# A change to a kernel

A Trainium2 kernel in Tile for eight cores. Each change is traced through the code before it is run; then its result is given, and at the end why.

## The inputs

From the reference program:

~~~python
D_MODEL = 1024
BATCH = 1
SEQ = 512
DEPTH = 1
GRID_W = 64
HEAD_DIM = 64
ATTN_HEADS = 8
ATTN_KV_HEADS = 2
ATTN_GROUP = ATTN_HEADS // ATTN_KV_HEADS
ROPE_THETA = 10000.0
Q_BLOCK = 128
HGRN_HEADS = 8
HGRN_KEY_DIM = 64
HGRN_VAL_DIM = 64
HGRN_CHUNK = 32
ATTN_WIDTH = ATTN_HEADS * HEAD_DIM
KV_WIDTH = ATTN_KV_HEADS * HEAD_DIM
HGRN_KW = HGRN_HEADS * HGRN_KEY_DIM
HGRN_VW = HGRN_HEADS * HGRN_VAL_DIM
D_FF = 2816
NORM_EPS = 1e-6
IN_SPLITS = (ATTN_WIDTH, KV_WIDTH, KV_WIDTH, HGRN_KW, HGRN_KW, HGRN_KW, HGRN_VW, HGRN_VW, D_MODEL, D_MODEL)
IN_WIDTH = 3 * KV_WIDTH + ATTN_WIDTH - KV_WIDTH + 3 * HGRN_KW + 2 * HGRN_VW + 2 * D_MODEL
kernel_name = "hybrid_gqa_axial_hgrn2_macaron"
_drawn_inputs = setup_float32
def setup_float32(seed: int = 0) -> dict:
    key = jax.random.key(0)
    ks = jax.random.split(key, 20)
    f32 = jnp.float32
    def w(k, shape, fan_in):
        return jax.random.normal(k, shape, f32) * (fan_in ** -0.5)
    def gain(k, shape):
        return 1.0 + 0.02 * jax.random.normal(k, shape, f32)
    return {
        "x": jax.random.normal(ks[0], (BATCH, SEQ, D_MODEL), f32),
        "ffn1_norm_g": gain(ks[1], (DEPTH, D_MODEL)),
        "ffn1_w_gate": w(ks[2], (DEPTH, D_MODEL, D_FF), D_MODEL),
        "ffn1_w_up": w(ks[3], (DEPTH, D_MODEL, D_FF), D_MODEL),
        "ffn1_w_down": w(ks[4], (DEPTH, D_FF, D_MODEL), D_FF),
        "mix_norm_g": gain(ks[5], (DEPTH, D_MODEL)),
        "w_in": w(ks[6], (DEPTH, D_MODEL, IN_WIDTH), D_MODEL),
        "q_norm_g": gain(ks[7], (DEPTH, HEAD_DIM)),
        "k_norm_g": gain(ks[8], (DEPTH, HEAD_DIM)),
        "hgrn_lb_logits": 0.1 * jax.random.normal(ks[9], (2, DEPTH + 1, HGRN_KW), f32),
        "hgrn_out_norm_g": gain(ks[10], (DEPTH, HGRN_VW)),
        "w_branch_attn": w(ks[11], (DEPTH, ATTN_WIDTH, D_MODEL), ATTN_WIDTH),
        "w_branch_hgrn": w(ks[12], (DEPTH, HGRN_VW, D_MODEL), HGRN_VW),
        "w_out": w(ks[13], (DEPTH, D_MODEL, D_MODEL), D_MODEL),
        "ffn2_norm_g": gain(ks[14], (DEPTH, D_MODEL)),
        "ffn2_w_gate": w(ks[15], (DEPTH, D_MODEL, D_FF), D_MODEL),
        "ffn2_w_up": w(ks[16], (DEPTH, D_MODEL, D_FF), D_MODEL),
        "ffn2_w_down": w(ks[17], (DEPTH, D_FF, D_MODEL), D_FF),
        "final_norm_g": gain(ks[18], (D_MODEL,)),
    }
def setup_float32(seed=0):
    import zlib
    import numpy as np
    out = dict(_drawn_inputs(seed))
    spreads = {}
    factors = {'ffn1_norm_g': 5.869,
     'mix_norm_g': 5.759,
     'q_norm_g': 8.0,
     'k_norm_g': 8.0,
     'hgrn_lb_logits': 8.0,
     'hgrn_out_norm_g': 8.0,
     'ffn2_norm_g': 7.548,
     'final_norm_g': 2.91}
    for name, (base, spread) in spreads.items():
        noise = np.random.default_rng([zlib.crc32(name.encode()), seed]).standard_normal(out[name].shape)
        drawn = base * np.exp(spread * noise) if base else spread * noise
        out[name] = __import__('jax').numpy.asarray(drawn.astype(out[name].dtype))
    for name, factor in factors.items():
        out[name] = (out[name] * factor).astype(out[name].dtype)
    return out
def setup_inputs():
    return {k: jnp.asarray(v).astype(jnp.bfloat16) for k, v in setup_float32(0).items()}
~~~

## The kernel

This version passes the check below. Parts that the changes do not touch are left out, as marked.

~~~python
import numpy as np
import ml_dtypes
import concourse.bass as bass
from concourse import mybir
from concourse.libnrt import PhysicalAddress, logical_to_physical_core_id, get_dma_mask_from_physical
BF = mybir.dt.bfloat16
F16 = mybir.dt.float16
F32 = mybir.dt.float32
AF = mybir.ActivationFunctionType
OP = mybir.AluOpType
AX = mybir.AxisListType
EPS = 1e-6
def input_shard_spec():
    w4 = ("core_b", "hbm")
    return {
        "x": (None, "core_a", None),
        "ffn1_w_gate": (None, None, w4), "ffn1_w_up": (None, None, w4), "ffn1_w_down": (None, w4, None),
        "ffn2_w_gate": (None, None, w4), "ffn2_w_up": (None, None, w4), "ffn2_w_down": (None, w4, None),
        "w_branch_attn": (None, None, "hbm"), "w_branch_hgrn": (None, None, "hbm"),
        "w_out": (None, "hbm", None),
        "hgrn_lb_logits": (None, None, "hbm"), "hgrn_out_norm_g": (None, "hbm"),
    }
# ... lines 23 to 27 left out
def count(arm, lg):
    base = arm.logical - arm.logical % 8
    ph = logical_to_physical_core_id(base + lg, arm.node_id_4)
    return bin(get_dma_mask_from_physical(ph, arm.pa.phys)).count("1")
# ... lines 32 to 45 left out
    mask = np.zeros((128, 2, 128), ml_dtypes.bfloat16)
# ... lines 47 to 54 left out
def kernel(tc, ins, outs):
    nc = tc.nc
    V, A, T, G, SP = nc.vector, nc.scalar, nc.tensor, nc.gpsimd, nc.sync
# ... lines 58 to 63 left out
    d_pair = nc.inline_tensor((np.tile(eye[:64, :64], (2, 2))).astype(np.float32), name="c_pair")
    d_rope = nc.inline_tensor(rope_consts(), name="c_rope")
    SYNC = mybir.DependencyInfo(mybir.DependencyClass.Sync, mybir.DependencyReason.DATA)
    with tc.sbuf_pool(name="w", bufs=1) as wp, tc.psum_pool(name="ps", bufs=5) as pp:
        def sb(shape, dt, name, tag=None):
            return wp.tile(shape, dt, name=name, tag=tag or name)
        def bank(name, dt=F32, hold=False):
            return pp.tile([128, 512] if dt == F32 else [128, 1024], dt, name=name, tag="hold" if hold else "bank", bufs=3 if hold else 5)
        gates = {}
        def load(out, in_, gate=None):
            d = SP.dma_start(out=out, in_=in_)
            if gate is not None:
                gates.setdefault(gate, []).append(d)
            return d
        def mark(gate, inst):
            for d in gates.pop(gate, ()):
                tc.add_manual_dep(d.ins, inst.ins.name, SYNC, reason="load window " + gate)
# ... lines 81 to 84 left out
        ident = sb([128, 128], BF, "ident")
        gain_r = sb([24, 128], BF, "gain_r")
        xin = sb([128, 2, 1024], BF, "xin", tag="b4")
# ... lines 88 to 94 left out
        A.dma_start(out=ident[:], in_=d_id[:, :])
# ... lines 96 to 135 left out
        msk = sb([128, 2, 128], BF, "msk")
# ... lines 137 to 142 left out
        wba = sb([128, 4, 512], BF, "wba")
        wbh = sb([128, 4, 512], BF, "wbh")
# ... lines 145 to 147 left out
        hng = sb([128, 256], BF, "hng")
# ... lines 149 to 166 left out
        for c in range(2):
            load(fng[64 * c:64 * c + 64, :], ins["final_norm_g"][512 * c:512 * c + 512].partition_broadcast(64), "g7")
        load(pairm[:], d_pair[:, :], "g7")
        r1 = sb([128, 3, 1024], BF, "r1")
        kv = sb([128, 4, 192], F16, "kv")
        rs = sb([128, 3, 2, 2, 66], BF, "rs")
        oa = sb([128, 4, 128], BF, "oa")
        oh = sb([128, 4, 128], BF, "oh")
        r2 = sb([128, 1024], BF, "r2")
        hxo = sb([128, 8, 128], BF, "hxo")
        ryo = sb([128, 8], F32, "ryo")
        x2r = sb([128, 512], BF, "x2r")
        r3 = sb([128, 4, 512], BF, "r3")
        outb = sb([128, 8, 512], BF, "outb")
        nhalf = sb([128, 8], F32, "nhalf")
        ones = sb([128, 128], F32, "ones")
        wu = sb([128, 512], BF, "wu", tag="ex")
        V.memset(wu[:], 0.0)
        G.memset(nhalf[:], -0.5)
        rc2 = sb([128, 3], F32, "rc2")
# ... lines 187 to 194 left out
        def rstd_of(ss, n, scale, name, eng=None):
            o = sb([128, n], F32, name)
            (eng or G).tensor_scalar(out=o[:], in0=ss, scalar1=scale, scalar2=EPS, op0=OP.mult, op1=OP.add)
            G.tensor_tensor(out=o[:], in0=o[:], in1=nhalf[:, 0:n], op=OP.pow)
            return o
        with tc.collective(replica_groups=[list(range(8))],
                           shared_outs=[r1[:], kv[:], rs[:], oa[:], oh[:], r2[:], hxo[:], ryo[:], x2r[:], r3[:], outb[:]], sems=19) as cc, \
                tc.manual_schedule(engines={mybir.EngineType.PE, mybir.EngineType.Activation, mybir.EngineType.DVE, mybir.EngineType.Pool}):
            sem = cc.sems
            POOL = [mybir.EngineType.Pool]
            LAG, NLOC = 3, 5
# ... lines 206 to 208 left out
            def switch(lag=LAG):
                idx = len(sent)
                sent.append({})
                lo, done[0] = done[0], max(done[0], idx - lag + 1)
                for arm in tc.SwitchCoreId(POOL, n=128):
                    key = (arm.logical, arm.pa.phys)
                    for i_ in range(lo, idx - lag + 1):
                        drain(arm, key, i_)
                    yield (arm, idx, key)
# ... lines 218 to 221 left out
            def send(ctx, lg, dst, src, s):
                arm, idx, key = ctx
                pa, mask = peer(arm, lg)
                cc.remote_dma(dst, src, remote_sem=s, pid=pa.pnc, routing_id=pa.rid, dma_engine_mask=mask, local_sem=local[idx % NLOC])
                n_, srcs = sent[idx].get(key, (0, []))
                sent[idx][key] = (n_ + bin(mask).count("1"), srcs + [src])
            def warm(n, name):
                b_ = bank(name, hold=True)
                for _ in range(n):
                    T.matmul(b_[:], lhsT=wu[:, 0:128], rhs=wu[:], start=True, stop=True)
            warm(9, "wua")
# ... lines 233 to 257 left out
            R = sb([128, 256], F32, "R")
# ... lines 259 to 298 left out
            p1 = sb([128, 2, 1024], BF, "p1", tag="a4")
            for j in range(2):
                for n in range(2):
                    bd = bank(f"bd{j}{n}", hold=True)
                    for m in range(6):
                        mw = 128 if m < 5 else 64
                        mm = T.matmul(bd[:], lhsT=hT[0:mw, m, 128 * j:128 * j + 128], rhs=d1[0:mw, m, 512 * n:512 * n + 512],
                                      start=(m == 0), stop=(m == 5))
                        if j == 1 and n == 0 and m == 0:
                            mark("g0", mm)
                    A.activation(p1[:, j, 512 * n:512 * n + 256], bd[:, 0:256], AF.Copy, scale=0.5)
                    V.tensor_scalar(out=p1[:, j, 512 * n + 256:512 * n + 512], in0=bd[:, 256:512], scalar1=0.5, scalar2=None, op0=OP.mult)
                    if j == 1:
                        for ctx in switch():
                            arm = ctx[0]
                            lg = arm.logical % 8
                            send(ctx, lg ^ 1, r1[:, 2, 512 * n:512 * n + 512], p1[:, 1, 512 * n:512 * n + 512], sem[1 + 11 * n])
                            cc.wait_inc(sem[1 + 11 * n], count(arm, lg ^ 1), acquire=[r1[:, 2, 512 * n:512 * n + 512]])
                if j == 0:
                    A.activation(lbt[:], lbd[:].rearrange("p a b -> p (a b)"), AF.Tanh, scale=0.5)
                    V.tensor_scalar(out=lbt[:], in0=lbt[:], scalar1=-0.25, scalar2=-0.25, op0=OP.mult, op1=OP.add)
                    for ctx in switch():
                        arm = ctx[0]
                        lg = arm.logical % 8
                        send(ctx, lg ^ 2, r1[:, lg & 1, :], p1[:, 0, :], sem[0])
                        send(ctx, lg ^ 3, r1[:, lg & 1, :], p1[:, 0, :], sem[0])
                        cc.wait_inc(sem[0], count(arm, lg ^ 2) + count(arm, lg ^ 3), acquire=[r1[:, 0:2, :]])
            def sum_exchange(srcs, gcol, name, gate=None, gate_at=0, halves=True):
                hx = sb([128, 8, 128], BF, name)
                bs = [bank(name + "a"), bank(name + "b")]
                bx = [bank(name + "c", hold=True), bank(name + "d", hold=True)]
                last = len(srcs) - 1
                for i, s_ in enumerate(srcs):
                    for q_ in range(2):
                        for k in range(4 * q_, 4 * q_ + 4):
                            mm = T.matmul(bs[q_][:, 128 * (k % 4):128 * (k % 4) + 128], lhsT=s_[:, 128 * k:128 * k + 128], rhs=ident[:],
                                          start=(i == 0 and k % 4 == 0), stop=(i == last), skip_group_check=True)
                            if gate and i == gate_at and k == 0:
                                mark(gate, mm)
                        if i == last and q_ == 0 and halves:
                            T.matmul(bx[0][:], lhsT=ident[:], rhs=s_[:, 0:512], start=False, stop=True, skip_group_check=True)
                    for q_ in range(2):
                        if not (i == last and q_ == 0 and halves):
                            T.matmul(bx[q_][:], lhsT=ident[:], rhs=s_[:, 512 * q_:512 * q_ + 512], start=(i == 0), stop=(i == last), skip_group_check=True)
                for q_ in range(2):
                    V.tensor_tensor(out=hx[:, 4 * q_:4 * q_ + 4, :], in0=bs[q_][:].rearrange("p (k t) -> p k t", k=4),
                                    in1=gains[:, gcol + 4 * q_:gcol + 4 * q_ + 4].unsqueeze(2).to_broadcast([128, 4, 128]), op=OP.mult)
                ss = sb([128, 2], F32, name + "ss")
                for q_ in range(2):
                    A.activation(junk[:, 512 * q_:512 * q_ + 512], bx[q_][:], AF.Square, accum_out=ss[:, q_:q_ + 1])
                rr_ = sb([128, 2], F32, name + "r")
                V.scalar_tensor_tensor(out=rr_[:], in0=ss[:, 0:1].to_broadcast([128, 2]), scalar=ss[:, 1:2], in1=rc2[:, 0:2], op0=OP.add, op1=OP.mult)
                V.tensor_tensor(out=rr_[:], in0=rr_[:], in1=re2[:, 0:2], op=OP.add)
                G.tensor_tensor(out=rr_[:], in0=rr_[:], in1=nhalf[:, 0:2], op=OP.pow)
                xb = sb([128, 1024], BF, name + "x", tag="j2" if name == "hx2" else name + "x")
                return hx, rr_, xb, bx
            hx1, rx2, x1, bx1 = sum_exchange([xin[:, 1, :], r1[:, 0, :], r1[:, 1, :], p1[:, 1, :], r1[:, 2, :]], 8, "hx1", "g1", 3)
            rx, rxh = rx2[:, 0:1], rx2[:, 1:2]
            def proj(o, w, b_, lo=0):
                for k in range(8):
                    mm = T.matmul(b_[:, lo:lo + w], lhsT=hx1[:, k, :], rhs=wslice(o, w)[:, k, :], start=(k == 0), stop=(k == 7))
                return mm
# ... lines 361 to 377 left out
            nrx = sb([128, 1], F32, "nrx")
# ... lines 379 to 386 left out
            ssq = sb([128, 4], F32, "ssq")
# ... lines 388 to 411 left out
            eQ = sb([128, 2, 2, 256], BF, "eQ")
# ... lines 413 to 418 left out
            sqq = sb([128, 4, 64], F32, "sqq", tag="sgx")
# ... lines 420 to 435 left out
            V.tensor_scalar(out=hi[:], in0=bhi[:, 0:256], scalar1=rx, scalar2=None, op0=OP.mult)
            rope(G, 2, 4, 1)
            G.tensor_tensor(out=qr[:], in0=ra[:, 2:6, :], in1=rb[:, 2:6, :], op=OP.add)
            k3 = sb([128, 512], BF, "k3", tag="kx")
            V.tensor_tensor(out=k3[:], in0=kb[:], in1=eT[:], op=OP.mult)
            def kmm(d, p):
                bk = bank(f"bk{d}{p}")
                mm = T.matmul(bk[:], lhsT=lf[:, 256 * d + 128 * p:256 * d + 128 * p + 128], rhs=hcs[:, d, 0:512], start=True, stop=True)
                A.activation(eK[:, d, p, :], bk[:], AF.Exp)
                return mm
# ... lines 446 to 481 left out
                T.transpose(pq[:, 128 * p:128 * p + 128], qr[:, 2 * p:2 * p + 2, :].rearrange("p a b -> p (a b)"), ident16[:])
            qT = sb([128, 2, 128], F16, "qT")
            V.tensor_copy(qT[:].rearrange("p a b -> p (a b)"), pq[:, 0:256])
            V.tensor_reduce(out=ssq[:], in_=sqq[:], axis=AX.X, op=OP.add)
            rq = rstd_of(ssq[:], 4, 1.0 / 64, "rq", V)
            mx = sb([128, 4], F32, "mx")
            nb = sb([128, 4], F32, "nb")
            sums = sb([128, 4], F32, "sums")
            rsum = sb([128, 4], F32, "rsum")
            qsc = sb([128, 4], F32, "qsc")
            P = sb([128, 4, 512], F16, "P", tag="a4")
            PT = sb([128, 4, 4, 128], F16, "PT", tag="b4")
            q12 = sb([128, 2, 2, 2, 128], BF, "q12", tag="q12x")
            kK = sb([128, 2, 2, 4, 128], BF, "kK", tag="g6")
            bg_ = bank("pg", hold=True)
            proj(1408, 256, bg_)
            def kq(d):
                for p in range(2):
                    V.tensor_tensor(out=kK[:, d, p], in0=eK[:, d, p, :].rearrange("q (n s) -> q n s", n=4),
                                    in1=qkT[:, 2 + 2 * d + p, :].unsqueeze(1).to_broadcast([128, 4, 128]), op=OP.mult)
                    G.tensor_tensor(out=q12[:, d, p], in0=eQ[:, d, p, :].rearrange("q (a t) -> q a t", a=2),
                                    in1=qkT[:, p, :].unsqueeze(1).to_broadcast([128, 2, 128]), op=OP.mult)
            V.tensor_scalar(out=qsc[:], in0=rq[:], scalar1=0.125, scalar2=None, op0=OP.mult)
            bsa = []
            def score(hd):
                e, p = hd % 2, hd // 2
                b_ = bank(f"sa{hd}")
                bsa.append(b_)
                T.matmul(b_[:], lhsT=qT[64 * e:64 * e + 64, p, :], rhs=kv[64 * e:64 * e + 64, :, 0:128], start=True, stop=True)
                V.tensor_reduce(out=mx[:, hd:hd + 1], in_=b_[:], axis=AX.X, op=OP.max)
                V.tensor_scalar(out=nb[:, hd:hd + 1], in0=mx[:, hd:hd + 1], scalar1=qsc[:, hd:hd + 1], scalar2=-1.0, op0=OP.mult, op1=OP.mult)
                A.activation(P[:, hd, :], b_[:], AF.Exp, scale=qsc[:, hd:hd + 1], bias=nb[:, hd:hd + 1], accum_out=sums[:, hd:hd + 1])
            kq(0)
            score(0)
            score(1)
            kq(1)
            bga = bank("pga", hold=True)
            proj(1664, 512, bga)
            score(2)
            score(3)
            sc = [bank("sce"), bank("sco")]
            for d in range(2):
                for p in range(2):
                    for n in range(4):
                        for e in range(2):
                            i = 2 * p + d
                            T.matmul(sc[e][:, 128 * i + 32 * n:128 * i + 32 * n + 32], lhsT=kK[64 * e:64 * e + 64, d, p, n, :],
                                     rhs=q12[64 * e:64 * e + 64, d, p, 0, 32 * n:32 * n + 32], start=True, stop=True)
            sT = sb([128, 2, 2, 2, 128], BF, "sT", tag="thx")
            def pt(pr):
                bt = bank(f"bt{pr}", F16)
                for i in range(8):
                    hd, j = 2 * pr + i // 4, i % 4
                    T.transpose(bt[:, 128 * i:128 * i + 128], P[:, hd, 128 * j:128 * j + 128], ident16[:])
                return bt
            bt0 = pt(0)
            A.activation(PT[:, 0:2].rearrange("q a b c -> q (a b c)"), bt0[:], AF.Copy)
            for e in range(2):
                V.scalar_tensor_tensor(out=sT[:, e].rearrange("q p d t -> q p (d t)"), in0=sc[e][:].rearrange("q (p x) -> q p x", p=2), scalar=1e30,
                                       in1=msk[:].rearrange("q d t -> q (d t)").unsqueeze(1).to_broadcast([128, 2, 256]), op0=OP.min, op1=OP.mult)
            st = sb([128, 2, 2, 64], F32, "st")
            S = sb([128, 2, 2, 64], BF, "S")
            def dec(i):
                return rs[:, i, :, :, 64:65].to_broadcast([128, 2, 2, 64])
            bt1 = pt(1)
            A.activation(PT[:, 2:3].rearrange("q a b c -> q (a b c)"), bt1[:, 0:512], AF.Copy)
            V.tensor_copy(PT[:, 3:4].rearrange("q a b c -> q (a b c)"), bt1[:, 512:1024])
            A.preload_act_table_set("silu_and_others")
            V.reciprocal(rsum[:], sums[:])
            V.tensor_tensor(out=st[:], in0=rs[:, 0, :, :, 0:64], in1=dec(1), op=OP.mult)
            V.tensor_tensor(out=st[:], in0=st[:], in1=rs[:, 1, :, :, 0:64], op=OP.add)
            bh = [bank("bhe"), bank("bho")]
            for e in range(2):
                for p in range(2):
                    hd = 2 * p + e
                    o_ = bh[e][:, 64 * p:64 * p + 64]
                    for d in range(2):
                        T.matmul(o_, lhsT=sT[:, e, p, d, :], rhs=hi[:, 64 * hd:64 * hd + 64], start=(d == 0 and p == 0), stop=False, skip_group_check=True)
            bo = bank("bo")
            for hd in range(4):
                for j in range(4):
                    T.matmul(bo[:, 64 * hd:64 * hd + 64], lhsT=PT[:, hd, j, :], rhs=kv[:, j, 128:192], start=(j == 0), stop=(j == 3))
            ob = sb([128, 4, 64], BF, "ob")
            V.tensor_tensor(out=st[:], in0=st[:], in1=dec(2), op=OP.mult)
            V.tensor_tensor(out=S[:], in0=st[:], in1=rs[:, 2, :, :, 0:64], op=OP.add)
            V.tensor_tensor(out=ob[:], in0=bo[:, 0:256].rearrange("q (a b) -> q a b", a=4), in1=rsum[:].unsqueeze(2).to_broadcast([128, 4, 64]), op=OP.mult)
            sgn = sb([128, 256], F32, "sgn", tag="sgx")
            A.activation(sgn[:], bg_[:, 0:256], AF.Silu, scale=rx)
            tga = sb([128, 512], BF, "tga")
            A.activation(tga[:], bga[:], AF.Tanh, scale=rxh)
            for p in range(2):
                for e in range(2):
                    for d in range(2):
                        mm = T.matmul(bh[e][:, 64 * p:64 * p + 64], lhsT=q12[64 * e:64 * e + 64, d, p, 1, :], rhs=S[64 * e:64 * e + 64, d, p, :],
                                      start=False, stop=(d == 1), skip_group_check=True)
            mark("g4", mm)
            po = bank("po", BF)
            for p in range(2):
                T.transpose(po[:, 128 * p:128 * p + 128], ob[:, 2 * p:2 * p + 2, :].rearrange("q a b -> q (a b)"), ident[:])
            so = sb([128, 2, 2, 64], F32, "so")
            sso = sb([128, 4], F32, "sso")
            of = sb([128, 2, 2, 64], F32, "of", tag="ehx")
            bhv = [bh[e][:, 0:128].rearrange("q (p x) -> q p x", p=2) for e in range(2)]
            for e in range(2):
                A.activation(so[:, :, e, :], bhv[e], AF.Square)
            V.tensor_copy(oa[:, 0:2, :].rearrange("q a b -> q (a b)"), po[:, 0:256])
            V.tensor_tensor(out=sgn[:], in0=sgn[:], in1=hng[:], op=OP.mult)
            V.tensor_reduce(out=sso[:], in_=so[:].rearrange("q a b c -> q (a b) c"), axis=AX.X, op=OP.add)
            for ctx in switch():
                arm = ctx[0]
                lg = arm.logical % 8
                send(ctx, lg ^ 1, oa[:, 2:4, :], oa[:, 0:2, :], sem[4])
                cc.wait_inc(sem[4], count(arm, lg ^ 1), acquire=[oa[:, 2:4, :]])
            ro = rstd_of(sso[:], 4, 1.0 / 64, "ro", V)
            for e in range(2):
                V.tensor_tensor(out=of[:, :, e, :], in0=bhv[e], in1=sgn[:].rearrange("q (p e x) -> q p e x", p=2, e=2)[:, :, e, :], op=OP.mult)
            bgb = bank("pgb", hold=True)
            proj(2176, 512, bgb)
            tgb = sb([128, 512], BF, "tgb")
            A.activation(tgb[:], bgb[:], AF.Tanh, scale=rxh)
            og = sb([128, 256], BF, "og")
            V.tensor_tensor(out=og[:].rearrange("q (a b) -> q a b", a=4), in0=of[:].rearrange("q a b c -> q (a b) c"), in1=ro[:].unsqueeze(2).to_broadcast([128, 4, 64]), op=OP.mult)
            ph = bank("pho", BF)
# ... lines 605 to 609 left out
                lg = arm.logical % 8
                send(ctx, lg ^ 1, oh[:, 2:4, :], oh[:, 0:2, :], sem[5])
                cc.wait_inc(sem[5], count(arm, lg ^ 1), acquire=[oh[:, 2:4, :]])
            ya = bank("ya")
            yh = bank("yh")
            for b_, o_, w_ in ((ya, oa, wba), (yh, oh, wbh)):
                for k in range(4):
                    mm = T.matmul(b_[:], lhsT=o_[:, k, :], rhs=w_[:, k, :], start=(k == 0), stop=(k == 3))
                    if k == 0 and b_ is ya:
                        mark("g5", mm)
            m1 = sb([128, 512], BF, "m1", tag="ex")
            m2 = sb([128, 512], BF, "m2", tag="kx")
            V.scalar_tensor_tensor(out=m1[:], in0=tga[:], scalar=1.0, in1=ya[:], op0=OP.add, op1=OP.mult)
            for q_ in range(2):
                V.scalar_tensor_tensor(out=m2[:, 256 * q_:256 * q_ + 256], in0=tgb[:, 256 * q_:256 * q_ + 256], scalar=1.0, in1=yh[:, 256 * q_:256 * q_ + 256], op0=OP.add, op1=OP.mult)
            pm = [bank("pma"), bank("pmb")]
            mT = sb([128, 4, 128], BF, "mT")
            for q_ in range(2):
                for k in range(2 * q_, 2 * q_ + 2):
                    for i, m_ in enumerate((m1, m2)):
                        T.matmul(pm[q_][:, 128 * (k % 2):128 * (k % 2) + 128], lhsT=m_[:, 128 * k:128 * k + 128], rhs=ident[:],
                                 start=(i == 0), stop=(i == 1))
                A.activation(mT[:, 2 * q_:2 * q_ + 2].rearrange("q a b -> q (a b)"), pm[q_][:, 0:256], AF.Copy, scale=0.5)
            p2 = sb([128, 1024], BF, "p2", tag="q12x")
            for n in range(2):
# ... lines 635 to 639 left out
                for ctx in switch():
                    arm = ctx[0]
                    lg = arm.logical % 8
                    send(ctx, lg ^ 1, r2[:, 512 * n:512 * n + 512], p2[:, 512 * n:512 * n + 512], sem[6 + 5 * n])
                    cc.wait_inc(sem[6 + 5 * n], count(arm, lg ^ 1), acquire=[r2[:, 512 * n:512 * n + 512]])
            hx2, ry2, x2, bx2 = sum_exchange([x1, p2, r2], 16, "hx2", "g6", 2)
            ry = ry2[:, 0:1]
            for ctx in switch():
# ... lines 648 to 667 left out
            def gu(j, c):
                hx, r_ = ((hxo, ryo[:, 0:1]), (hx2, ry))[j]
                bb_ = [bank(f"bg2{j}{c}"), bank(f"bu2{j}{c}")]
                for i in range(2):
                    for k in range(8):
                        mm = T.matmul(bb_[i][:, 0:352], lhsT=hx[:, k, :], rhs=gu2[c][:, i, k, :], start=(k == 0), stop=(k == 7))
                o = 352 * c
                A.activation(s2[:, j, o:o + 352], bb_[0][:, 0:352], AF.Silu, scale=r_)
                V.scalar_tensor_tensor(out=h2[:, j, o:o + 352], in0=bb_[1][:, 0:352], scalar=r_, in1=s2[:, j, o:o + 352], op0=OP.mult, op1=OP.mult)
                return mm
            def tr(j):
                bt2 = bank(f"bt2{j}", BF)
                for m in range(6):
                    mw = 128 if m < 5 else 64
                    T.transpose(bt2[0:mw, 128 * m:128 * m + 128], h2[:, j, 128 * m:128 * m + mw], ident[:])
                V.tensor_copy(h2T[:, j, 0:5, :].rearrange("q a b -> q (a b)"), bt2[:, 0:640])
                V.tensor_copy(h2T[0:64, j, 5, :], bt2[0:64, 640:768])
            p3 = sb([128, 2, 1024], BF, "p3", tag="a4")
            def down(j):
                for n in range(2):
                    bd2 = bank(f"bd2{j}{n}", hold=True)
                    for m in range(6):
                        mw = 128 if m < 5 else 64
                        T.matmul(bd2[:], lhsT=h2T[0:mw, j, m, :], rhs=d2[0:mw, m, 512 * n:512 * n + 512], start=(m == 0), stop=(m == 5))
                    A.activation(p3[:, j, 512 * n:512 * n + 256], bd2[:, 0:256], AF.Copy, scale=0.5)
                    V.tensor_scalar(out=p3[:, j, 512 * n + 256:512 * n + 512], in0=bd2[:, 256:512], scalar1=0.5, scalar2=None, op0=OP.mult)
                    for ctx in switch():
                        arm = ctx[0]
                        lg = arm.logical % 8
                        for t_ in range(4):
                            if ((t_ >> 1) == ((lg >> 1) & 1)) == (j == 1):
                                send(ctx, (lg & 4) | t_, r3[64 * n:64 * n + 64, lg & 3, :],
                                     p3[64 * (t_ & 1):64 * (t_ & 1) + 64, j, 512 * n:512 * n + 512], sem[9])
                        if j == 1 and n == 1:
                            cc.wait_inc(sem[9], sum(2 * count(arm, (lg & 4) | t_) for t_ in range(4)), acquire=[r3[:]])
# ... lines 703 to 705 left out
            gu(0, 0)
            tr(1)
            gu(0, 1)
            tr(0)
            fin = bank("fin")
            T.matmul(fin[:], lhsT=ident[:], rhs=x2r[:], start=True, stop=False)
            down(0)
            down(1)
            for t_ in range(4):
                T.matmul(fin[:], lhsT=ident[:], rhs=r3[:, t_, :], start=False, stop=(t_ == 3))
            ssf = sb([128, 1], F32, "ssf")
# ... lines 717 to 735 left out
~~~

## The check

Each version is built for the chip and then run in the instruction-level simulator with its race detector on. The run must end, and the outputs must be finite and agree with the reference within bounds. A version can fail by a data race, a semaphore race, a deadlock, NaN or inf, wrong values, a read of memory that it has not written, or a refusal by the build. The simulator fills memory that was never written with NaN and refuses most reads of bytes that still belong to an earlier tile. Tile gives a tile its slot at its first write; tiles of one tag take their slots in the order in which the code first writes them, while other ready work may be reordered; a deadlock over slots is found when the kernel is built.

## Change 1, to the kernel above

~~~diff
--- before.py
+++ after.py
@@ -167,12 +167,13 @@
         for c in range(2):
             load(fng[64 * c:64 * c + 64, :], ins["final_norm_g"][512 * c:512 * c + 512].partition_broadcast(64), "g7")
         load(pairm[:], d_pair[:, :], "g7")
-        r1 = sb([128, 3, 1024], BF, "r1")
+        ra1 = [sb([128, 512], BF, f"ra1{n}") for n in range(2)]
+        rb1 = [sb([128, 512], BF, f"rb1{n}") for n in range(2)]
         kv = sb([128, 4, 192], F16, "kv")
         rs = sb([128, 3, 2, 2, 66], BF, "rs")
         oa = sb([128, 4, 128], BF, "oa")
         oh = sb([128, 4, 128], BF, "oh")
-        r2 = sb([128, 1024], BF, "r2")
+        r2 = [sb([128, 512], BF, f"r2{n}") for n in range(2)]
         hxo = sb([128, 8, 128], BF, "hxo")
         ryo = sb([128, 8], F32, "ryo")
         x2r = sb([128, 512], BF, "x2r")
@@ -198,7 +199,7 @@
             G.tensor_tensor(out=o[:], in0=o[:], in1=nhalf[:, 0:n], op=OP.pow)
             return o
         with tc.collective(replica_groups=[list(range(8))],
-                           shared_outs=[r1[:], kv[:], rs[:], oa[:], oh[:], r2[:], hxo[:], ryo[:], x2r[:], r3[:], outb[:]], sems=19) as cc, \
+                           shared_outs=[ra1[0][:], ra1[1][:], rb1[0][:], rb1[1][:], kv[:], rs[:], oa[:], oh[:], r2[0][:], r2[1][:], hxo[:], ryo[:], x2r[:], r3[:], outb[:]], sems=20) as cc, \
                 tc.manual_schedule(engines={mybir.EngineType.PE, mybir.EngineType.Activation, mybir.EngineType.DVE, mybir.EngineType.Pool}):
             sem = cc.sems
             POOL = [mybir.EngineType.Pool]
@@ -225,8 +226,8 @@
                 cc.remote_dma(dst, src, remote_sem=s, pid=pa.pnc, routing_id=pa.rid, dma_engine_mask=mask, local_sem=local[idx % NLOC])
                 n_, srcs = sent[idx].get(key, (0, []))
                 sent[idx][key] = (n_ + bin(mask).count("1"), srcs + [src])
-            def warm(n, name):
-                b_ = bank(name, hold=True)
+            def warm(n, name, hold=True):
+                b_ = bank(name, hold=hold)
                 for _ in range(n):
                     T.matmul(b_[:], lhsT=wu[:, 0:128], rhs=wu[:], start=True, stop=True)
             warm(9, "wua")
@@ -299,47 +300,52 @@
             p1 = sb([128, 2, 1024], BF, "p1", tag="a4")
             for j in range(2):
                 for n in range(2):
+                    c_ = slice(512 * n, 512 * n + 512)
                     bd = bank(f"bd{j}{n}", hold=True)
                     for m in range(6):
                         mw = 128 if m < 5 else 64
                         mm = T.matmul(bd[:], lhsT=hT[0:mw, m, 128 * j:128 * j + 128], rhs=d1[0:mw, m, 512 * n:512 * n + 512],
-                                      start=(m == 0), stop=(m == 5))
+                                      start=(m == 0), stop=(j == 0 and m == 5))
                         if j == 1 and n == 0 and m == 0:
                             mark("g0", mm)
-                    A.activation(p1[:, j, 512 * n:512 * n + 256], bd[:, 0:256], AF.Copy, scale=0.5)
-                    V.tensor_scalar(out=p1[:, j, 512 * n + 256:512 * n + 512], in0=bd[:, 256:512], scalar1=0.5, scalar2=None, op0=OP.mult)
                     if j == 1:
-                        for ctx in switch():
-                            arm = ctx[0]
-                            lg = arm.logical % 8
-                            send(ctx, lg ^ 1, r1[:, 2, 512 * n:512 * n + 512], p1[:, 1, 512 * n:512 * n + 512], sem[1 + 11 * n])
-                            cc.wait_inc(sem[1 + 11 * n], count(arm, lg ^ 1), acquire=[r1[:, 2, 512 * n:512 * n + 512]])
+                        T.matmul(bd[:], lhsT=ident[:], rhs=ra1[n][:], start=False, stop=True)
+                    sc_ = 1.0 if j == 0 else 0.5
+                    A.activation(p1[:, j, 512 * n:512 * n + 256], bd[:, 0:256], AF.Copy, scale=sc_)
+                    V.tensor_scalar(out=p1[:, j, 512 * n + 256:512 * n + 512], in0=bd[:, 256:512], scalar1=sc_, scalar2=None, op0=OP.mult)
+                    for ctx in switch():
+                        arm = ctx[0]
+                        lg = arm.logical % 8
+                        if j == 0:
+                            send(ctx, lg ^ 2, ra1[n][:], p1[:, 0, c_], sem[0 if n == 0 else 13 + 6])
+                            cc.wait_inc(sem[0 if n == 0 else 13 + 6], count(arm, lg ^ 2), acquire=[ra1[n][:]])
+                        else:
+                            send(ctx, lg ^ 1, rb1[n][:], p1[:, 1, c_], sem[1 if n == 0 else 12])
+                            cc.wait_inc(sem[1 if n == 0 else 12], count(arm, lg ^ 1), acquire=[rb1[n][:]])
                 if j == 0:
                     A.activation(lbt[:], lbd[:].rearrange("p a b -> p (a b)"), AF.Tanh, scale=0.5)
                     V.tensor_scalar(out=lbt[:], in0=lbt[:], scalar1=-0.25, scalar2=-0.25, op0=OP.mult, op1=OP.add)
-                    for ctx in switch():
-                        arm = ctx[0]
-                        lg = arm.logical % 8
-                        send(ctx, lg ^ 2, r1[:, lg & 1, :], p1[:, 0, :], sem[0])
-                        send(ctx, lg ^ 3, r1[:, lg & 1, :], p1[:, 0, :], sem[0])
-                        cc.wait_inc(sem[0], count(arm, lg ^ 2) + count(arm, lg ^ 3), acquire=[r1[:, 0:2, :]])
+            def col(s_, o, w):
+                return s_[o // 512][:, o % 512:o % 512 + w] if isinstance(s_, list) else s_[:, o:o + w]
             def sum_exchange(srcs, gcol, name, gate=None, gate_at=0, halves=True):
                 hx = sb([128, 8, 128], BF, name)
                 bs = [bank(name + "a"), bank(name + "b")]
                 bx = [bank(name + "c", hold=True), bank(name + "d", hold=True)]
                 last = len(srcs) - 1
                 for i, s_ in enumerate(srcs):
+                    if i == last:
+                        warm(3, name + "w")
                     for q_ in range(2):
                         for k in range(4 * q_, 4 * q_ + 4):
-                            mm = T.matmul(bs[q_][:, 128 * (k % 4):128 * (k % 4) + 128], lhsT=s_[:, 128 * k:128 * k + 128], rhs=ident[:],
+                            mm = T.matmul(bs[q_][:, 128 * (k % 4):128 * (k % 4) + 128], lhsT=col(s_, 128 * k, 128), rhs=ident[:],
                                           start=(i == 0 and k % 4 == 0), stop=(i == last), skip_group_check=True)
                             if gate and i == gate_at and k == 0:
                                 mark(gate, mm)
                         if i == last and q_ == 0 and halves:
-                            T.matmul(bx[0][:], lhsT=ident[:], rhs=s_[:, 0:512], start=False, stop=True, skip_group_check=True)
+                            T.matmul(bx[0][:], lhsT=ident[:], rhs=col(s_, 0, 512), start=False, stop=True, skip_group_check=True)
                     for q_ in range(2):
                         if not (i == last and q_ == 0 and halves):
-                            T.matmul(bx[q_][:], lhsT=ident[:], rhs=s_[:, 512 * q_:512 * q_ + 512], start=(i == 0), stop=(i == last), skip_group_check=True)
+                            T.matmul(bx[q_][:], lhsT=ident[:], rhs=col(s_, 512 * q_, 512), start=(i == 0), stop=(i == last), skip_group_check=True)
                 for q_ in range(2):
                     V.tensor_tensor(out=hx[:, 4 * q_:4 * q_ + 4, :], in0=bs[q_][:].rearrange("p (k t) -> p k t", k=4),
                                     in1=gains[:, gcol + 4 * q_:gcol + 4 * q_ + 4].unsqueeze(2).to_broadcast([128, 4, 128]), op=OP.mult)
@@ -352,7 +358,7 @@
                 G.tensor_tensor(out=rr_[:], in0=rr_[:], in1=nhalf[:, 0:2], op=OP.pow)
                 xb = sb([128, 1024], BF, name + "x", tag="j2" if name == "hx2" else name + "x")
                 return hx, rr_, xb, bx
-            hx1, rx2, x1, bx1 = sum_exchange([xin[:, 1, :], r1[:, 0, :], r1[:, 1, :], p1[:, 1, :], r1[:, 2, :]], 8, "hx1", "g1", 3)
+            hx1, rx2, x1, bx1 = sum_exchange([xin[:, 1, :], p1[:, 1, :], rb1], 8, "hx1", "g1", 1)
             rx, rxh = rx2[:, 0:1], rx2[:, 1:2]
             def proj(o, w, b_, lo=0):
                 for k in range(8):
@@ -436,6 +442,8 @@
             V.tensor_scalar(out=hi[:], in0=bhi[:, 0:256], scalar1=rx, scalar2=None, op0=OP.mult)
             rope(G, 2, 4, 1)
             G.tensor_tensor(out=qr[:], in0=ra[:, 2:6, :], in1=rb[:, 2:6, :], op=OP.add)
+            V.tensor_reduce(out=ssq[:], in_=sqq[:], axis=AX.X, op=OP.add)
+            rq = rstd_of(ssq[:], 4, 1.0 / 64, "rq", V)
             k3 = sb([128, 512], BF, "k3", tag="kx")
             V.tensor_tensor(out=k3[:], in0=kb[:], in1=eT[:], op=OP.mult)
             def kmm(d, p):
@@ -482,8 +490,6 @@
                 T.transpose(pq[:, 128 * p:128 * p + 128], qr[:, 2 * p:2 * p + 2, :].rearrange("p a b -> p (a b)"), ident16[:])
             qT = sb([128, 2, 128], F16, "qT")
             V.tensor_copy(qT[:].rearrange("p a b -> p (a b)"), pq[:, 0:256])
-            V.tensor_reduce(out=ssq[:], in_=sqq[:], axis=AX.X, op=OP.add)
-            rq = rstd_of(ssq[:], 4, 1.0 / 64, "rq", V)
             mx = sb([128, 4], F32, "mx")
             nb = sb([128, 4], F32, "nb")
             sums = sb([128, 4], F32, "sums")
@@ -495,13 +501,16 @@
             kK = sb([128, 2, 2, 4, 128], BF, "kK", tag="g6")
             bg_ = bank("pg", hold=True)
             proj(1408, 256, bg_)
+            eg = sb([128, 256], F32, "eg", tag="ehx")
+            A.activation(eg[:], bg_[:, 0:256], AF.Exp, scale=nrx[:, 0:1])
+            A.activation(eg[:], eg[:], AF.Ln, bias=1.0)
+            A.activation(eg[:], eg[:], AF.Exp, scale=-1.0)
             def kq(d):
                 for p in range(2):
                     V.tensor_tensor(out=kK[:, d, p], in0=eK[:, d, p, :].rearrange("q (n s) -> q n s", n=4),
                                     in1=qkT[:, 2 + 2 * d + p, :].unsqueeze(1).to_broadcast([128, 4, 128]), op=OP.mult)
-                    G.tensor_tensor(out=q12[:, d, p], in0=eQ[:, d, p, :].rearrange("q (a t) -> q a t", a=2),
+                    (V if d == 0 else G).tensor_tensor(out=q12[:, d, p], in0=eQ[:, d, p, :].rearrange("q (a t) -> q a t", a=2),
                                     in1=qkT[:, p, :].unsqueeze(1).to_broadcast([128, 2, 128]), op=OP.mult)
-            V.tensor_scalar(out=qsc[:], in0=rq[:], scalar1=0.125, scalar2=None, op0=OP.mult)
             bsa = []
             def score(hd):
                 e, p = hd % 2, hd // 2
@@ -509,47 +518,56 @@
                 bsa.append(b_)
                 T.matmul(b_[:], lhsT=qT[64 * e:64 * e + 64, p, :], rhs=kv[64 * e:64 * e + 64, :, 0:128], start=True, stop=True)
                 V.tensor_reduce(out=mx[:, hd:hd + 1], in_=b_[:], axis=AX.X, op=OP.max)
-                V.tensor_scalar(out=nb[:, hd:hd + 1], in0=mx[:, hd:hd + 1], scalar1=qsc[:, hd:hd + 1], scalar2=-1.0, op0=OP.mult, op1=OP.mult)
-                A.activation(P[:, hd, :], b_[:], AF.Exp, scale=qsc[:, hd:hd + 1], bias=nb[:, hd:hd + 1], accum_out=sums[:, hd:hd + 1])
+            def nbexp(pr):
+                V.scalar_tensor_tensor(out=nb[:, 2 * pr:2 * pr + 2], in0=mx[:, 2 * pr:2 * pr + 2], scalar=-1.0, in1=qsc[:, 2 * pr:2 * pr + 2], op0=OP.mult, op1=OP.mult)
+                for hd in range(2 * pr, 2 * pr + 2):
+                    A.activation(P[:, hd, :], bsa[hd][:], AF.Exp, scale=qsc[:, hd:hd + 1], bias=nb[:, hd:hd + 1], accum_out=sums[:, hd:hd + 1])
+            st = sb([128, 2, 2, 64], F32, "st")
+            S = sb([128, 2, 2, 64], BF, "S")
+            def dec(i):
+                return rs[:, i, :, :, 64:65].to_broadcast([128, 2, 2, 64])
+            V.tensor_scalar(out=qsc[:], in0=rq[:], scalar1=0.125, scalar2=None, op0=OP.mult)
             kq(0)
             score(0)
             score(1)
             kq(1)
-            bga = bank("pga", hold=True)
-            proj(1664, 512, bga)
-            score(2)
-            score(3)
+            sgn = sb([128, 256], F32, "sgn", tag="sgx")
+            V.scalar_tensor_tensor(out=sgn[:], in0=bg_[:, 0:256], scalar=rx, in1=eg[:], op0=OP.mult, op1=OP.mult)
+            G.tensor_tensor(out=sgn[:], in0=sgn[:], in1=hng[:], op=OP.mult)
             sc = [bank("sce"), bank("sco")]
-            for d in range(2):
+            def smm(d):
                 for p in range(2):
                     for n in range(4):
                         for e in range(2):
                             i = 2 * p + d
                             T.matmul(sc[e][:, 128 * i + 32 * n:128 * i + 32 * n + 32], lhsT=kK[64 * e:64 * e + 64, d, p, n, :],
                                      rhs=q12[64 * e:64 * e + 64, d, p, 0, 32 * n:32 * n + 32], start=True, stop=True)
+            smm(0)
+            nbexp(0)
+            bga = bank("pga", hold=True)
+            proj(1664, 512, bga)
+            smm(1)
+            score(2)
+            G.tensor_tensor(out=st[:], in0=rs[:, 0, :, :, 0:64], in1=dec(1), op=OP.mult)
+            G.tensor_tensor(out=st[:], in0=st[:], in1=rs[:, 1, :, :, 0:64], op=OP.add)
+            G.tensor_tensor(out=st[:], in0=st[:], in1=dec(2), op=OP.mult)
+            G.tensor_tensor(out=S[:], in0=st[:], in1=rs[:, 2, :, :, 0:64], op=OP.add)
+            bgb = bank("pgb", hold=True)
+            proj(2176, 512, bgb)
             sT = sb([128, 2, 2, 2, 128], BF, "sT", tag="thx")
+            def mask(e):
+                V.scalar_tensor_tensor(out=sT[:, e].rearrange("q p d t -> q p (d t)"), in0=sc[e][:].rearrange("q (p x) -> q p x", p=2), scalar=1e30,
+                                       in1=msk[:].rearrange("q d t -> q (d t)").unsqueeze(1).to_broadcast([128, 2, 256]), op0=OP.min, op1=OP.mult)
             def pt(pr):
                 bt = bank(f"bt{pr}", F16)
                 for i in range(8):
                     hd, j = 2 * pr + i // 4, i % 4
                     T.transpose(bt[:, 128 * i:128 * i + 128], P[:, hd, 128 * j:128 * j + 128], ident16[:])
                 return bt
-            bt0 = pt(0)
-            A.activation(PT[:, 0:2].rearrange("q a b c -> q (a b c)"), bt0[:], AF.Copy)
-            for e in range(2):
-                V.scalar_tensor_tensor(out=sT[:, e].rearrange("q p d t -> q p (d t)"), in0=sc[e][:].rearrange("q (p x) -> q p x", p=2), scalar=1e30,
-                                       in1=msk[:].rearrange("q d t -> q (d t)").unsqueeze(1).to_broadcast([128, 2, 256]), op0=OP.min, op1=OP.mult)
-            st = sb([128, 2, 2, 64], F32, "st")
-            S = sb([128, 2, 2, 64], BF, "S")
-            def dec(i):
-                return rs[:, i, :, :, 64:65].to_broadcast([128, 2, 2, 64])
-            bt1 = pt(1)
-            A.activation(PT[:, 2:3].rearrange("q a b c -> q (a b c)"), bt1[:, 0:512], AF.Copy)
-            V.tensor_copy(PT[:, 3:4].rearrange("q a b c -> q (a b c)"), bt1[:, 512:1024])
-            A.preload_act_table_set("silu_and_others")
-            V.reciprocal(rsum[:], sums[:])
-            V.tensor_tensor(out=st[:], in0=rs[:, 0, :, :, 0:64], in1=dec(1), op=OP.mult)
-            V.tensor_tensor(out=st[:], in0=st[:], in1=rs[:, 1, :, :, 0:64], op=OP.add)
+            mask(0)
+            mask(1)
+            score(3)
+            nbexp(1)
             bh = [bank("bhe"), bank("bho")]
             for e in range(2):
                 for p in range(2):
@@ -557,48 +575,28 @@
                     o_ = bh[e][:, 64 * p:64 * p + 64]
                     for d in range(2):
                         T.matmul(o_, lhsT=sT[:, e, p, d, :], rhs=hi[:, 64 * hd:64 * hd + 64], start=(d == 0 and p == 0), stop=False, skip_group_check=True)
-            bo = bank("bo")
-            for hd in range(4):
-                for j in range(4):
-                    T.matmul(bo[:, 64 * hd:64 * hd + 64], lhsT=PT[:, hd, j, :], rhs=kv[:, j, 128:192], start=(j == 0), stop=(j == 3))
-            ob = sb([128, 4, 64], BF, "ob")
-            V.tensor_tensor(out=st[:], in0=st[:], in1=dec(2), op=OP.mult)
-            V.tensor_tensor(out=S[:], in0=st[:], in1=rs[:, 2, :, :, 0:64], op=OP.add)
-            V.tensor_tensor(out=ob[:], in0=bo[:, 0:256].rearrange("q (a b) -> q a b", a=4), in1=rsum[:].unsqueeze(2).to_broadcast([128, 4, 64]), op=OP.mult)
-            sgn = sb([128, 256], F32, "sgn", tag="sgx")
-            A.activation(sgn[:], bg_[:, 0:256], AF.Silu, scale=rx)
-            tga = sb([128, 512], BF, "tga")
-            A.activation(tga[:], bga[:], AF.Tanh, scale=rxh)
             for p in range(2):
                 for e in range(2):
                     for d in range(2):
                         mm = T.matmul(bh[e][:, 64 * p:64 * p + 64], lhsT=q12[64 * e:64 * e + 64, d, p, 1, :], rhs=S[64 * e:64 * e + 64, d, p, :],
                                       start=False, stop=(d == 1), skip_group_check=True)
-            mark("g4", mm)
-            po = bank("po", BF)
-            for p in range(2):
-                T.transpose(po[:, 128 * p:128 * p + 128], ob[:, 2 * p:2 * p + 2, :].rearrange("q a b -> q (a b)"), ident[:])
             so = sb([128, 2, 2, 64], F32, "so")
             sso = sb([128, 4], F32, "sso")
             of = sb([128, 2, 2, 64], F32, "of", tag="ehx")
             bhv = [bh[e][:, 0:128].rearrange("q (p x) -> q p x", p=2) for e in range(2)]
+            bt0 = pt(0)
+            V.tensor_copy(PT[:, 0:2].rearrange("q a b c -> q (a b c)"), bt0[:])
             for e in range(2):
                 A.activation(so[:, :, e, :], bhv[e], AF.Square)
-            V.tensor_copy(oa[:, 0:2, :].rearrange("q a b -> q (a b)"), po[:, 0:256])
-            V.tensor_tensor(out=sgn[:], in0=sgn[:], in1=hng[:], op=OP.mult)
             V.tensor_reduce(out=sso[:], in_=so[:].rearrange("q a b c -> q (a b) c"), axis=AX.X, op=OP.add)
-            for ctx in switch():
-                arm = ctx[0]
-                lg = arm.logical % 8
-                send(ctx, lg ^ 1, oa[:, 2:4, :], oa[:, 0:2, :], sem[4])
-                cc.wait_inc(sem[4], count(arm, lg ^ 1), acquire=[oa[:, 2:4, :]])
             ro = rstd_of(sso[:], 4, 1.0 / 64, "ro", V)
             for e in range(2):
                 V.tensor_tensor(out=of[:, :, e, :], in0=bhv[e], in1=sgn[:].rearrange("q (p e x) -> q p e x", p=2, e=2)[:, :, e, :], op=OP.mult)
-            bgb = bank("pgb", hold=True)
-            proj(2176, 512, bgb)
-            tgb = sb([128, 512], BF, "tgb")
-            A.activation(tgb[:], bgb[:], AF.Tanh, scale=rxh)
+            bt1 = pt(1)
+            mark("g4", mm)
+            A.activation(PT[:, 2:3].rearrange("q a b c -> q (a b c)"), bt1[:, 0:512], AF.Copy)
+            A.preload_act_table_set("silu_and_others")
+            V.tensor_copy(PT[:, 3:4].rearrange("q a b c -> q (a b c)"), bt1[:, 512:1024])
             og = sb([128, 256], BF, "og")
             V.tensor_tensor(out=og[:].rearrange("q (a b) -> q a b", a=4), in0=of[:].rearrange("q a b c -> q (a b) c"), in1=ro[:].unsqueeze(2).to_broadcast([128, 4, 64]), op=OP.mult)
             ph = bank("pho", BF)
@@ -610,23 +608,43 @@
                 lg = arm.logical % 8
                 send(ctx, lg ^ 1, oh[:, 2:4, :], oh[:, 0:2, :], sem[5])
                 cc.wait_inc(sem[5], count(arm, lg ^ 1), acquire=[oh[:, 2:4, :]])
+            V.reciprocal(rsum[:], sums[:])
+            bo = bank("bo")
+            for hd in range(4):
+                for j in range(4):
+                    T.matmul(bo[:, 64 * hd:64 * hd + 64], lhsT=PT[:, hd, j, :], rhs=kv[:, j, 128:192], start=(j == 0), stop=(j == 3))
+            ob = sb([128, 4, 64], BF, "ob")
+            V.tensor_tensor(out=ob[:], in0=bo[:, 0:256].rearrange("q (a b) -> q a b", a=4), in1=rsum[:].unsqueeze(2).to_broadcast([128, 4, 64]), op=OP.mult)
+            po = bank("po", BF)
+            for p in range(2):
+                T.transpose(po[:, 128 * p:128 * p + 128], ob[:, 2 * p:2 * p + 2, :].rearrange("q a b -> q (a b)"), ident[:])
+            V.tensor_copy(oa[:, 0:2, :].rearrange("q a b -> q (a b)"), po[:, 0:256])
+            for ctx in switch():
+                arm = ctx[0]
+                lg = arm.logical % 8
+                send(ctx, lg ^ 1, oa[:, 2:4, :], oa[:, 0:2, :], sem[4])
+                cc.wait_inc(sem[4], count(arm, lg ^ 1), acquire=[oa[:, 2:4, :]])
+            tga = sb([128, 512], BF, "tga")
+            A.activation(tga[:], bga[:], AF.Tanh, scale=rxh)
+            tgb = sb([128, 512], BF, "tgb")
+            A.activation(tgb[:], bgb[:], AF.Tanh, scale=rxh)
             ya = bank("ya")
             yh = bank("yh")
-            for b_, o_, w_ in ((ya, oa, wba), (yh, oh, wbh)):
+            for b_, o_, w_ in ((yh, oh, wbh), (ya, oa, wba)):
                 for k in range(4):
                     mm = T.matmul(b_[:], lhsT=o_[:, k, :], rhs=w_[:, k, :], start=(k == 0), stop=(k == 3))
-                    if k == 0 and b_ is ya:
+                    if k == 0 and b_ is yh:
                         mark("g5", mm)
             m1 = sb([128, 512], BF, "m1", tag="ex")
             m2 = sb([128, 512], BF, "m2", tag="kx")
-            V.scalar_tensor_tensor(out=m1[:], in0=tga[:], scalar=1.0, in1=ya[:], op0=OP.add, op1=OP.mult)
+            V.scalar_tensor_tensor(out=m2[:], in0=tgb[:], scalar=1.0, in1=yh[:], op0=OP.add, op1=OP.mult)
             for q_ in range(2):
-                V.scalar_tensor_tensor(out=m2[:, 256 * q_:256 * q_ + 256], in0=tgb[:, 256 * q_:256 * q_ + 256], scalar=1.0, in1=yh[:, 256 * q_:256 * q_ + 256], op0=OP.add, op1=OP.mult)
+                V.scalar_tensor_tensor(out=m1[:, 256 * q_:256 * q_ + 256], in0=tga[:, 256 * q_:256 * q_ + 256], scalar=1.0, in1=ya[:, 256 * q_:256 * q_ + 256], op0=OP.add, op1=OP.mult)
             pm = [bank("pma"), bank("pmb")]
             mT = sb([128, 4, 128], BF, "mT")
             for q_ in range(2):
                 for k in range(2 * q_, 2 * q_ + 2):
-                    for i, m_ in enumerate((m1, m2)):
+                    for i, m_ in enumerate((m2, m1)):
                         T.matmul(pm[q_][:, 128 * (k % 2):128 * (k % 2) + 128], lhsT=m_[:, 128 * k:128 * k + 128], rhs=ident[:],
                                  start=(i == 0), stop=(i == 1))
                 A.activation(mT[:, 2 * q_:2 * q_ + 2].rearrange("q a b -> q (a b)"), pm[q_][:, 0:256], AF.Copy, scale=0.5)
@@ -640,8 +658,8 @@
                 for ctx in switch():
                     arm = ctx[0]
                     lg = arm.logical % 8
-                    send(ctx, lg ^ 1, r2[:, 512 * n:512 * n + 512], p2[:, 512 * n:512 * n + 512], sem[6 + 5 * n])
-                    cc.wait_inc(sem[6 + 5 * n], count(arm, lg ^ 1), acquire=[r2[:, 512 * n:512 * n + 512]])
+                    send(ctx, lg ^ 1, r2[n][:], p2[:, 512 * n:512 * n + 512], sem[6 + 5 * n])
+                    cc.wait_inc(sem[6 + 5 * n], count(arm, lg ^ 1), acquire=[r2[n][:]])
             hx2, ry2, x2, bx2 = sum_exchange([x1, p2, r2], 16, "hx2", "g6", 2)
             ry = ry2[:, 0:1]
             for ctx in switch():
@@ -683,8 +701,8 @@
                 V.tensor_copy(h2T[:, j, 0:5, :].rearrange("q a b -> q (a b)"), bt2[:, 0:640])
                 V.tensor_copy(h2T[0:64, j, 5, :], bt2[0:64, 640:768])
             p3 = sb([128, 2, 1024], BF, "p3", tag="a4")
-            def down(j):
-                for n in range(2):
+            def down(j, n):
+                if True:
                     bd2 = bank(f"bd2{j}{n}", hold=True)
                     for m in range(6):
                         mw = 128 if m < 5 else 64
@@ -706,11 +724,13 @@
             gu(0, 0)
             tr(1)
             gu(0, 1)
+            down(1, 0)
             tr(0)
+            down(0, 0)
+            down(0, 1)
+            down(1, 1)
             fin = bank("fin")
             T.matmul(fin[:], lhsT=ident[:], rhs=x2r[:], start=True, stop=False)
-            down(0)
-            down(1)
             for t_ in range(4):
                 T.matmul(fin[:], lhsT=ident[:], rhs=r3[:, t_, :], start=False, stop=(t_ == 3))
             ssf = sb([128, 1], F32, "ssf")
~~~

### Trace

1. The hunks, in order.
 - r1 becomes `ra1[n]` and `rb1[n]`, four [128, 512] BF tiles. r2 becomes a list of two. `shared_outs` follows and sems goes 19 to 20.
 - `warm` gains a `hold` argument, default True.
 - The j/n loop: both j send per half. j=1 adds `ra1[n]` into bd through `ident`. Semaphores are 0, 19, 1, 12.
 - `sum_exchange`: `col` picks from lists, and `warm(3, name + "w")` runs at the last source. It touches tag hold and tile `wu`.
 - ssq and rq move up. `eg` (tag ehx) replaces Silu with Exp, Ln, Exp.
 - Scores, masks, state, bh, bt, bo, oa and oh are reordered. q12 for d=0 moves to V, st and S to G.
 - yh now precedes ya and m2 precedes m1 (tags kx, ex).
 - r2 sends go per tile. `down(j, n)` is reordered and `fin` comes later.

2. FFN1 arithmetic. Before, a core summed its own p1[1], p1[1] of lg^1, and p1[0] of lg^2 and lg^3, each scaled 0.5. Now j=0 sends unscaled p1[0] to lg^2, and j=1 forms 0.5*(bd + ra1). The partner lg^1 does the same with data from lg^3, so own plus `rb1` holds the same four terms. The group in bd opens at m=0 and closes on the `ident` matmul, because `stop=(j == 0 and m == 5)` is False for j=1. Values agree.

3. Semaphores of that loop. Do two increments mix? Trip j=0,n=0 uses sem[0] and waits `count(arm, lg ^ 2)`; j=0,n=1 uses index 13+6=19, inside sems=20; j=1 uses 1 and 12. Each has one sender and one wait, and the partner relation is symmetric. In the printed lines nothing else uses 19.

4. p1 was followed by some number of unseen switches before P reuses tag a4; the number after the last p1 send is unchanged, and the lag counts from that last send. `drain` is left out, so nothing more can be read there.

5. Hold slots (3) in the first `sum_exchange`. First writes run bd00, bd01, bd10, bd11, hx1c, hx1d, hx1w. bd11 waits for bd00's copies; hx1c, hx1d and hx1w wait for bd01, bd10 and bd11, each evacuated by A and V instructions that wait only on matmuls ahead on TensorE. The bank hx1w is never read and frees after its matmuls. pg, pga and pgb follow, and some of bx1's readers are in lines left out. No cycle shows here.

6. What do the three matmuls of `warm` read? `T.matmul(b_[:], lhsT=wu[:, 0:128], rhs=wu[:], start=True, stop=True)`. `wu` is `sb([128, 512], BF, "wu", tag="ex")`, from pool w with bufs=1. Tag ex has one slot. `wu` takes it at `V.memset(wu[:], 0.0)`.

7. Who else has tag ex? `m1 = sb([128, 512], BF, "m1", tag="ex")`, first written by `V.scalar_tensor_tensor(out=m1[:, 256 * q_:...` after ya. Other holders may sit in lines left out; m1 suffices. m1 needs the slot, which is free only when every access to `wu` has completed.

8. When is the last access to `wu`? In the printed passing code the reader is `warm(9, "wua")`, long before m1. Now `sum_exchange` calls warm twice: "hx1w" in the first call and "hx2w" in the second, `sum_exchange([x1, p2, r2], 16, "hx2", "g6", 2)`. The hx1w read comes before m1 and is harmless as far as m1 goes. The hx2w read comes after it: for i=2, the last source, three matmuls read `wu`.

9. The dependency chain. m1's first write waits for `wu`'s release, which waits for the hx2w matmuls. Those stand on TensorE behind the pm matmuls with `lhsT=m_`, which read m1. PE, DVE, Activation and Pool are under `tc.manual_schedule`, so hx2w is not moved in front of them. pm needs m1, m1 needs the slot, the slot needs hx2w, and hx2w is behind pm. With bufs=1 no other slot exists.

10. Could the slot instead be handed over early, so that hx2w reads m1's bytes? A tile keeps its slot until all its accessors are done, so the late reader holds it and the allocation stalls. A refused stale read is the less likely shape.

11. Remaining places. `eg` uses ehx before `of`; `of` is written after `sgn` has read `eg`, in order on V. `sgn` (tag sgx) is first written after V's reduce of sqq, which moved up; sqq's writer lies in lines left out. nrx's value is also unseen; if it is -rx, the three activations give a sigmoid.

12. Bank tag (5 slots) through attention. First writes: sa0, sa1, sce, sco, sa2, sa3, bhe, bho, bt0, bt1. At sa3 the masks have been issued ahead on V and free sce and sco; bt0 sits beside sa2, sa3, bhe, bho as the fifth, and bt1 takes a slot freed by `nbexp(1)`. That works out.

13. hng. `G.tensor_tensor(out=sgn[:], ... in1=hng[:]` now stands on G ahead of S, on which the g4 matmul depends. Its load and gate are left out, so no finding is made.

14. FFN2 tail. The sem[9] wait still hangs on j=1, n=1, now the last `down`, after all four send rounds; p3 regions are disjoint. `down(1, 0)` follows `tr(1)`, whose V copies write h2T[:, 1]. Nothing breaks.

15. Weighing. The one certain fault is the read of `wu` at hx2w, which keeps slot ex occupied while m1 needs it and stands behind m1's readers. It holds on every schedule that keeps the written engine order. The forecast is a deadlock over the single ex slot, found while the kernel is built, before any value is computed.

Verdict before the run: it deadlocks (chance of passing: 3 in 100).

### Result

The version deadlocked.

~~~text
concourse.bass_interp.DeadlockException: Deadlock detected!
Tile eT_1721 (needed by I-1722, InstActivation from kernel.py::416) is waiting for a slot of tag 'ex' of pool 'w' (bufs=1); all of that tag's slots are held by wu_197.
If the tiles on a line above must be live at the same time, raise bufs= for their tag or give some of them another tag.
Core 0, ins I-153, InstDMACopy from kernel.py::74 deadlocked waiting for instruction I-2421, InstMatmult from kernel.py::467 to complete in instruction I-153
Core 0, ins I-156, InstDMACopy from kernel.py::74 deadlocked waiting for instruction I-2421, InstMatmult from kernel.py::467 to complete in instruction I-156
Core 0, ins I-156, InstDMACopy from kernel.py::74 deadlocked waiting for instruction I-153, InstDMACopy from kernel.py::74 to start in instruction I-156
Core 0, ins I-157, InstDMACopy from kernel.py::74 deadlocked waiting for instruction I-156, InstDMACopy from kernel.py::74 to start in instruction I-157
Core 0, ins I-161, InstDMACopy from kernel.py::74 deadlocked waiting for instruction I-2421, InstMatmult from kernels/til
~~~

## Trying a fix

Steps 6 to 9 found it: wu_197 holds the one slot of tag 'ex' for the hx2w matmuls added by `warm(3, name + "w")`. The first waiter is eT_1721 for I-1722, earlier than m1. The message is cut; `wu` needs a slot of its own.

~~~diff
--- before.py
+++ after.py
@@ -182,5 +182,5 @@
         nhalf = sb([128, 8], F32, "nhalf")
         ones = sb([128, 128], F32, "ones")
-        wu = sb([128, 512], BF, "wu", tag="ex")
+        wu = sb([128, 512], BF, "wu")
         V.memset(wu[:], 0.0)
         G.memset(nhalf[:], -0.5)
~~~

With its own tag `wu` stays live through both new warm calls, while eT and m1 share ex without it. The tag adds 1024 bytes per partition, and the split of r1 gave back 2048. The hold and bank counts close in the printed order. The risk left is a hidden second fault: the load and gate of hng, now read on Pool ahead of S, and the writer of sqq are left out. A pass is more likely than not. Chance of passing: 77 in 100.

The patched version passed the check.

The run confirms that a separate tag ends the deadlock and that the feared second fault in hng or sqq does not show in the check; the patched version was not run on a chip. The patch cures the fault, adds no ordering and keeps every hunk of the change. It gives up 1024 bytes per partition. The other hunks passed together and no run tested one alone. No other printed place needs the mend.

## Why change 1 failed

A tile gives up its slot only when all its accessors are done, and this tag has bufs=1. DVE, in its fixed order, cannot pass the k3 multiply, which reads `eT`, to write the m1 and m2 that the pm matmuls read. In the earlier kernel the only printed reader of `wu` is `warm(9, "wua")`, well ahead of `eT`, so the slot was free in time.

On a chip. The build stops while the instructions are being ordered, so no program exists and nothing reaches a chip.

The trace in hindsight. The forecast was right. Steps 6 to 9 decided it. Step 9 built the cycle on m1; the message stops earlier, at `eT`, whose first write is in lines left out. Step 7 allowed for that with "Other holders may sit in lines left out". The same chain through m1 would also close, since m1 shares the tag, but is not reached. Steps 4, 5, 11 and 13 rested partly on left-out lines (`drain`, some of the readers of bx1, `nrx` and the writer of sqq, the load of hng). The patched version, which passed with every other hunk unchanged, settles those open points for the check, and it agrees with steps 12 and 14, which found no fault.

To carry over. When a change adds a reader of an old tile, especially inside a helper called more than once, find the last call and check whether any later tile shares its tag with too few bufs and must be written, by data or by engine order, before that read.
